# A change to a kernel

A Trainium2 kernel in Tile. Each change is traced through the code before it is run; then its result is given, and at the end why.

## The inputs

From the reference program:

~~~python
D_MODEL = 1024
BATCH = 1
SEQ = 256
DEPTH = 2
HEAD_DIM = 64
ROPE_THETA = 10000.0
RET_HEADS = 4
RET_DK = 64
RET_DV = 64
RET_CHUNK = 128
SWA_Q_HEADS = 6
SWA_KV_HEADS = 2
SWA_WINDOW = 128
SWA_BLOCK = 128
MLA_HEADS = 6
MLA_Q_RANK = 384
MLA_KV_RANK = 256
MLA_NOPE = 64
MLA_ROPE = 32
MLA_V = 64
MLA_BLOCK = 128
RET_W = RET_HEADS * RET_DV
SWA_W = SWA_Q_HEADS * HEAD_DIM
MLA_W = MLA_HEADS * MLA_V
D_MIX = RET_W + SWA_W + MLA_W
IN_SIZES = (
    RET_HEADS * RET_DK,
    RET_HEADS * RET_DK,
    RET_W,
    RET_W,
    SWA_Q_HEADS * HEAD_DIM,
    SWA_KV_HEADS * HEAD_DIM,
    SWA_KV_HEADS * HEAD_DIM,
    MLA_Q_RANK,
    MLA_KV_RANK,
    MLA_ROPE,
)
IN_COLS = sum(IN_SIZES)
N_EXPERTS = 16
N_GROUPS = 4
EXPERTS_PER_GROUP = N_EXPERTS // N_GROUPS
TOP_K = 2
D_EXPERT = 256
DEEPNORM_ALPHA = (2 * DEPTH) ** 0.25
DEEPNORM_BETA = (8 * DEPTH) ** -0.25
LN_EPS = 1e-5
RMS_EPS = 1e-6
NEG_INF = -1e30
kernel_name = "hymba_style_ret_swa_mla_grouped_moe_deepnorm"
def setup_inputs(seed: int = 0) -> dict:
    key = jax.random.key(seed)
    ks = jax.random.split(key, 20)
    f32 = jnp.float32
    nrm = lambda k, shape, s: jax.random.normal(k, shape, f32) * s
    return {
        "x": nrm(ks[0], (BATCH, SEQ, D_MODEL), 1.0),
        "w_in": nrm(ks[1], (DEPTH, D_MODEL, IN_COLS), D_MODEL ** -0.5),
        "ret_gn_w": 1.0 + nrm(ks[2], (DEPTH, RET_W), 0.02),
        "swa_sinks": nrm(ks[3], (DEPTH, SWA_Q_HEADS), 0.5),
        "mla_q_norm_w": 1.0 + nrm(ks[4], (DEPTH, MLA_Q_RANK), 0.02),
        "mla_kv_norm_w": 1.0 + nrm(ks[5], (DEPTH, MLA_KV_RANK), 0.02),
        "mla_w_uq": nrm(ks[6], (DEPTH, MLA_Q_RANK, MLA_HEADS * (MLA_NOPE + MLA_ROPE)), MLA_Q_RANK ** -0.5),
        "mla_w_ukv": nrm(ks[7], (DEPTH, MLA_KV_RANK, MLA_HEADS * (MLA_NOPE + MLA_V)), MLA_KV_RANK ** -0.5),
        "w_out": nrm(ks[8], (DEPTH, D_MIX, D_MODEL), DEEPNORM_BETA * D_MIX ** -0.5),
        "ln1_g": 1.0 + nrm(ks[9], (DEPTH, D_MODEL), 0.02),
        "ln1_b": nrm(ks[10], (DEPTH, D_MODEL), 0.02),
        "router_w": nrm(ks[11], (D_MODEL, N_EXPERTS), D_MODEL ** -0.5),
        "router_bias": nrm(ks[12], (N_EXPERTS,), 0.01),
        "exp_w_gate_up": nrm(ks[13], (DEPTH, N_EXPERTS, D_MODEL, 2 * D_EXPERT), D_MODEL ** -0.5),
        "exp_w_down": nrm(ks[14], (DEPTH, N_EXPERTS, D_EXPERT, D_MODEL), DEEPNORM_BETA * D_EXPERT ** -0.5),
        "ln2_g": 1.0 + nrm(ks[15], (DEPTH, D_MODEL), 0.02),
        "ln2_b": nrm(ks[16], (DEPTH, D_MODEL), 0.02),
    }
def setup_inputs(seed=0):
    import zlib
    import numpy as np
    out = dict(_drawn_inputs(seed))
    spreads = {}
    factors = {'ret_gn_w': 8.0, 'swa_sinks': 8.0, 'mla_q_norm_w': 6.004, 'mla_kv_norm_w': 5.941}
    for name, (base, spread) in spreads.items():
        noise = np.random.default_rng([zlib.crc32(name.encode()), seed]).standard_normal(out[name].shape)
        drawn = base * np.exp(spread * noise) if base else spread * noise
        out[name] = __import__('jax').numpy.asarray(drawn.astype(out[name].dtype))
    for name, factor in factors.items():
        out[name] = (out[name] * factor).astype(out[name].dtype)
    return out
~~~

## The kernel

This version passes the check below. Parts that the changes do not touch are left out, as marked.

~~~python
import math
from contextlib import ExitStack
import numpy as np
import concourse.bass as bass
import concourse.tile as tile
from concourse import mybir
from concourse._compat import with_exitstack
F32 = mybir.dt.float32
F32R = mybir.dt.float32r
BF = mybir.dt.bfloat16
I32 = mybir.dt.int32
AF = mybir.ActivationFunctionType
OP = mybir.AluOpType
AX = mybir.AxisListType
DEPTH, D, S, C = 2, 1024, 256, 2336
NE, F = 16, 256
ALPHA = (2 * DEPTH) ** 0.25
LN_EPS, RMS_EPS = 1e-5, 1e-6
NEG = -1e30
CAP = 32
BIG, PICK = 1e30, 2e30
MLA_SCALE = 96.0 ** -0.5
SWA_SCALE = 0.125
K_COSR, K_SINR, K_COSM, K_SINM, K_CM, K_WIN, K_SLOT, K_KEEP = 0, 128, 256, 320, 384, 640, 896, 928
K_TRI, K_DEC, K_ID, K_N = 928, 1056, 2080, 2208
# ... lines 26 to 28 left out
    def trig(d, oc, os):
        inv = f(10000.0) ** (-np.arange(0, d, 2, dtype=f) / f(d))
        for t in range(2):
            ang = (np.arange(128, dtype=f) + f(128 * t))[:, None] * inv.astype(f)[None, :]
            c, s = np.cos(ang).astype(f), np.sin(ang).astype(f)
            out[:, oc + t * d:oc + (t + 1) * d] = np.concatenate([c, c], 1)
            out[:, os + t * d:os + (t + 1) * d] = np.concatenate([-s, s], 1)
# ... lines 36 to 51 left out
class Arena:
    def __init__(self, n):
        self.segs = [[0, n, 0]]
        self.used = {}
        self.clock = 0
    def take(self, n, top=False):
        fit = [s for s in self.segs if s[1] >= n]
        if not fit:
            return None
        if top:
            s = max(fit, key=lambda s: s[0])
        else:
            low = [s for s in fit if s[0] < LOW]
            after = [s for s in low if s[0] >= self.clock]
            s = (after or low or [min(fit, key=lambda s: s[1])])[0]
            self.clock = s[0] + n
        if top:
            off = s[0] + s[1] - n
        else:
            off = s[0]
            s[0] += n
        s[1] -= n
        if s[1] == 0:
            self.segs.remove(s)
        self.used[off] = n
        return off
    def give(self, off):
        n = self.used.pop(off)
        self.segs.append([off, n, 0])
        self.segs.sort()
        out = []
        for s in self.segs:
            if out and out[-1][0] + out[-1][1] == s[0]:
                out[-1][1] += s[1]
            else:
                out.append(s)
        self.segs = out
class Buf:
    def __init__(self, nc, base, arena, n, name, top=False):
        self.off = arena.take(n, top)
        assert self.off is not None, (name, n, arena.segs)
        self.nc, self.base, self.arena, self.n, self.name, self.t = nc, base, arena, n, name, {}
    def whole(self, dt):
        if dt not in self.t:
            w = 2 if dt == BF else 1
            h = self.nc.alloc_sbuf_tensor_at(self.name + {F32: "", F32R: "_r", BF: "_b"}[dt], [128, self.n * w], dt,
                                             offset=self.base + 4 * self.off)
            self.t[dt] = h.ap()
        return self.t[dt]
    @property
    def ap(self):
        return self.whole(F32)
    def v(self, a=0, b=None, *dims, r=False):
        p = self.whole(F32R if r else F32)[:, a:self.n if b is None else b]
        if len(dims) == 2:
            p = p.rearrange("p (a b) -> p a b", b=dims[1])
        elif len(dims) == 3:
            p = p.rearrange("p (a b c) -> p a b c", b=dims[1], c=dims[2])
        return p
    def part(self, a, b, dt):
        if (a, b, dt) not in self.t:
            h = self.nc.alloc_sbuf_tensor_at(f"{self.name}_{a}_{b}_{dt.name}", [128, (b - a) * (2 if dt == BF else 1)], dt,
                                             offset=self.base + 4 * (self.off + a))
            self.t[a, b, dt] = h.ap()
        return self.t[a, b, dt]
    def free(self):
        self.arena.give(self.off)
    def split(self):
        self.sub = Arena(self.n)
        return self
def f_(ap):
    return ap.bitcast(F32)
def dram(ap, off, dims):
    return bass.AP(tensor=ap.tensor, offset=ap.offset + off, ap=[list(d) for d in dims])
ARENA = 53200
UNIT = 4096
LN1 = "aa", "dd"
SLG = "aa"
HC = "aa", "aa"
OC = 0
OS = 1
LN2 = (("dd", "dd"), ("dd", "dd")), (("dd", "dd"), ("dd", "dd"))
EP = 0
# ... lines 135 to 137 left out
YB = 2
SUBE = "pp", "pp"
SUBN = 1
SUBH = "aa"
EVE = "aaaaaaaa", "adadadad"
LAG = 2
AHEAD = 4
RE = "ppp", "ppp"
NU = 11
LOW = ARENA - NU * UNIT
LIM = (2, 5, 6, 7, 8)
IFH = 2
NYE = 2
@with_exitstack
def hybrid_decoder_kernel(ctx: ExitStack, tc: tile.TileContext, x, w_in, ret_gn_w, swa_sinks,
                          mla_q_norm_w, mla_kv_norm_w, mla_w_uq, mla_w_ukv, w_out, ln1_g, ln1_b,
                          router_w, router_bias, exp_w_gate_up, exp_w_down, ln2_g, ln2_b, const, out,
                          probe=None):
    nc = tc.nc
    psum = ctx.enter_context(tc.tile_pool(name="ps", bufs=1, space=bass.MemoryType.PSUM))
    base = (nc.sbuf_base + 31) // 32 * 32
    nc.alloc_sbuf_tensor("slab", [128, ARENA], F32)
    P = psum.tile([128, 8, 512], F32, name="psum")
    arena = Arena(ARENA)
    nb = [0]
    def alloc(n, name, top=None, within=None):
        if within is not None:
            nb[0] += 1
            return Buf(nc, base + 4 * within.off, within.sub, n, f"{name}_{nb[0]}", True)
        if top is None:
            top = n >= 4096
        nb[0] += 1
        return Buf(nc, base, arena, n, f"{name}_{nb[0]}", top)
    act, dve, pe, gp = nc.scalar, nc.vector, nc.tensor, nc.gpsimd
    def copy(e, o, i):
        return act.activation(o, i, AF.Copy) if e is act else e.tensor_copy(o, i)
    def behind(earlier, *later):
        for i in later:
            tc.add_manual_dep(i.ins, earlier.ins.name, mybir.DependencyInfo(mybir.DependencyClass.NoSync, mybir.DependencyReason.DATA),
                              reason="issue order")
    hb = [None]
    Xb = alloc(2048, "x")
    X = [Xb.part(1024 * t, 1024 * t + 1024, F32) for t in range(2)]
    KB = alloc(K_KEEP, "const")
    IDR = alloc(128, "ident")
# ... lines 183 to 185 left out
    for t in range(2):
        nc.sync.dma_start(X[t], dram(x, 128 * t * D, [[D, 128], [1, D]]))
        if t == 0:
            nc.sync.dma_start(ids.ap, const[:, K_ID:K_ID + 128])
    dve.tensor_copy(idr, ids.ap)
    ids.free()
    def kc(o, n):
        return KB.v(o, o + n)
    def w_src(key):
        kind, l, i = key
        if kind == "in":
            n, o, r = width(i), 0, []
            for c in range(4):
                o = 0
                for c0, m in i:
                    r.append((2 * n * c, 2 * n * c + 2 * n, (2, n), dram(w_in, (l * D + 256 * c) * C + c0, [[C, 128], [128 * C, 2], [1, m]]),
                              slice(o, o + m)))
                    o += m
            return r
        if kind == "u":
            return ([(576 * c, 576 * c + 576, (1, 576), dram(mla_w_uq, (l * 384 + 128 * c) * 576, [[576, 128], [0, 1], [1, 576]]))
                     for c in range(3)] +
                    [(1728 + 768 * c, 2496 + 768 * c, (1, 768),
                      dram(mla_w_ukv, (l * 256 + 128 * c) * 768, [[768, 128], [0, 1], [1, 768]])) for c in range(2)])
        if kind == "out":
            return [(1024 * c, 1024 * c + 1024, (2, 512),
                     dram(w_out, (l * D + 256 * c) * D + 512 * i, [[D, 128], [128 * D, 2], [1, 512]])) for c in OUT_ORDER]
        if kind == "gu":
            g, h = i
            o = (l * NE + 4 * g) * D * 2 * F + 256 * h * 2 * F
            return [(1024 * e, 1024 * e + 1024, (2, 512), dram(exp_w_gate_up, o + e * D * 512, [[512, 128], [128 * 512, 2], [1, 512]]))
                    for e in range(4)]
        g, j = i
        o = (l * NE + 4 * g) * F * D + 512 * j
        return [(2048 * f, 2048 * f + 2048, (4, 512), dram(exp_w_down, o + 128 * f * D, [[D, 128], [F * D, 4], [1, 512]]))
                for f in range(2)]
    B4, B3, B2, B0, B1 = ((2048, 288), (1536, 128)), ((1664, 384),), ((1024, 512),), ((0, 512),), ((512, 512),)
    def width(blk):
        return sum(n for _, n in blk)
    OUT_ORDER = (3, 2, 1, 0)
    stream = []
    for l in range(DEPTH):
        stream += [("in", l, B4), ("in", l, B3), ("u", l, 0), ("in", l, B2), ("in", l, B0), ("in", l, B1),
                   ("out", l, 0), ("out", l, 1)]
        stream += [("gu", l, (0, h)) for h in range(4)]
        for g in range(1, 4):
            stream += ([("gu", l, (g, h)) for h in range(2)] + [("dn", l, (g - 1, j)) for j in range(2)] +
                       [("gu", l, (g, h)) for h in range(2, 4)])
        stream += [("dn", l, (3, j)) for j in range(2)]
    stream.reverse()
    W = {}
    live = [0]
    limit = [2]
    def pump(n=None):
        if n is not None:
            limit[0] = n
        while stream and live[0] < limit[0] * UNIT:
            key = stream.pop()
            b = alloc(UNIT, "w", True)
            live[0] += b.n
            for a, z, dims, src, *cols in w_src(key):
                o = b.part(a, z, F32).rearrange("p (a b) -> p a b", b=dims[1])
                nc.sync.dma_start(o[:, :, cols[0]] if cols else o, src)
            W[key] = b
    def wfree(key):
        b = W.pop(key)
        live[0] -= b.n
        b.free()
        pump()
    pump(LIM[0])
# ... lines 256 to 268 left out
    def hchunk(n):
        i = hstep[0] % 4
        hstep[0] += 1
        return hb[0].v(1024 * i, 1024 * i + n, r=True)
    trb = alloc(64, "tri")
    acc_i = [0]
    mis_i = [0]
    def acc():
        acc_i[0] += 1
        return (acc_i[0] - 1) % 4
    def mis():
        mis_i[0] += 1
        return 4 + (mis_i[0] - 1) % 4
    def transpose(o, i, n=128):
        pe.transpose(o, i, ident[:n, :n] if n != 128 else ident)
    first = [None]
    def load(o, src, after=None):
        i = nc.scalar.dma_start(o, src)
        if after is not None:
            behind(after, i)
    def norm_rows(l, g, b, after=None):
        for j, src in enumerate((g, b)):
            o, i = gbA.part(1024 * j, 1024 * j + 1024, F32), dram(src, l * D, [[0, 128], [1, D]])
            if after is None:
                nc.sync.dma_start(o, i)
            else:
                load(o, i, after)
    SX, GT, SMB = alloc(72, "route2"), alloc(1024, "gt"), alloc(256, "sm")
    MKB = [alloc(8, "mk") for t in range(2)]
# ... lines 298 to 304 left out
    def stat(n):
        if st_i[0] + n > 256:
            st_i[0] = 0
        o = st_i[0]
        st_i[0] += n
        return st.v(o, o + n)
    def rstd(var, eps, n, scale=1.0):
        a, b = stat(n), stat(n)
        dve.tensor_scalar(a, var, scale, eps, op0=OP.mult, op1=OP.add)
        last_pow[0] = gp.tensor_tensor(b, a, mhalf[:, 0:n], op=OP.pow)
        return b
# ... lines 316 to 319 left out
    def ln_stats(t, j, z):
        last_stats[0] = dve.bn_stats(lnst[:, t, 6 * j:6 * j + 6], z)
    class LayerNorm:
        def __init__(self, t, src, how):
            self.t, self.src, self.how = t, src, how
            self.mv = stat(2)
            dve.bn_aggr(self.mv, lnst[:, t].rearrange("p (a b) -> p a b", b=6))
            self.rs = rstd(self.mv[:, 1:2], LN_EPS / ALPHA ** 2, 1)
            self.pow = last_pow[0]
            if "a" in how[0] + how[1]:
                self.nm = stat(1)
                dve.scalar_tensor_tensor(self.nm, self.mv[:, 0:1], -1.0, self.rs, op0=OP.mult, op1=OP.mult)
        def half(self, j):
            js = slice(512 * j, 512 * j + 512)
            return X[self.t][:, js], *(gbA.part(1024 * i, 1024 * i + 1024, F32)[:, js] for i in range(2))
        def first(self):
            for j in range(2):
                o, g, b = self.half(j)
                if self.how[j][0] == "a":
                    act.activation(o, self.src[j], AF.Identity, bias=self.nm, scale=self.rs)
                else:
                    self.firsts = dve.scalar_tensor_tensor(o, self.src[j], self.mv[:, 0:1], g, op0=OP.subtract, op1=OP.mult)
        def second(self, after=None, halves=(0, 1)):
            for j in halves:
                o, g, b = self.half(j)
                if self.how[j][0] == "a":
                    for e, y, op in zip(self.how[j][1:], (g, b), (OP.mult, OP.add)):
                        (gp if e == "p" else dve).tensor_tensor(o, o, y, op=op)
                else:
                    i = dve.scalar_tensor_tensor(o, o, self.rs, b, op0=OP.mult, op1=OP.add)
                    if after is not None:
                        behind(after, i)
                    self.seconds = i
    def norm_of(t):
        mv = stat(2)
        dve.bn_aggr(mv, lnst[:, t].rearrange("p (a b) -> p a b", b=6))
        rs = rstd(mv[:, 1:2], LN_EPS, 1)
        nm = stat(1)
        gp.tensor_scalar(nm, mv[:, 0:1], rs, -1.0, op0=OP.mult, op1=OP.mult)
        return mv, rs, nm
    def normalize(t, how, mv, rs, nm):
        for j in range(2):
            z = X[t][:, 512 * j:512 * j + 512]
            if how[j] == "a":
                act.activation(z, z, AF.Identity, bias=nm, scale=rs)
            else:
                dve.tensor_scalar(z, z, mv[:, 0:1], rs, op0=OP.subtract, op1=OP.mult)
# ... lines 367 to 383 left out
    def split_w(b, o, n, h=None, e=None, after=None):
        h = hchunk(n) if h is None else h
        w, wl = b.part(o, o + n, F32), b.part(o, o + n, F32R)
        first[0] = act.activation(h, w, AF.Copy)
        i = (e or dve).tensor_tensor(wl, w, f_(h), op=OP.subtract)
        if after is not None:
            behind(after, i)
        last_split[0] = i
        return h, wl
    last_split = [None]
    early = []
    def mm3(o, xh, xl, wh, wl, first, last):
        pe.matmul(o, xh, wh, start=first, stop=False)
        pe.matmul(o, xh, wl, start=False, stop=False)
        pe.matmul(o, xl, wh, start=False, stop=last)
    def rope(o, i, cos, sin, nh, d):
        h = d // 2
        t2 = alloc(nh * d, "rope")
        tv = t2.v(0, None, nh, d)
        cb = cos[:, None, :].to_broadcast([128, nh, d])
        for s in range(2):
            dve.tensor_mul(tv[:, :, s * h:s * h + h], i[:, :, h - s * h:d - s * h],
                           sin[:, None, s * h:s * h + h].to_broadcast([128, nh, h]))
        dve.tensor_mul(o, i, cb)
        gp.tensor_tensor(o, o, tv, op=OP.add)
        t2.free()
    def mixers(l):
        if hb[0] is None:
            hb[0] = alloc(4096, "h")
        XHL = alloc(4096, "xT")
        XH, XL = XHL.v(0, 2048, 8, 256, r=True), XHL.v(2048, 4096, 8, 256, r=True)
# ... lines 415 to 422 left out
            def products(t, k):
                h, lo = hs[k // 2]
                wh, wl = (y[:, (k % 2) * n:(k % 2 + 1) * n] for y in (h, lo))
                mm3(P[:, banks[t], :n], XH[:, k, 128 * t:128 * t + 128], XL[:, k, 128 * t:128 * t + 128], wh, wl, k == 0, k == 7)
# ... lines 427 to 453 left out
        def rms(t, p, n, dst):
            junk = alloc(n, "junk")
            ss = stat(1)
            act.activation(junk.ap, p, AF.Square, accum_out=ss)
            rs = rstd(ss, RMS_EPS, 1, 1.0 / n)
            act.activation(dst, p, AF.Copy, scale=rs)
            junk.free()
        SV = alloc(256, "sv")
        sv = SV.v(0, None, 2, 128)
        CKV = alloc(512, "ckv")
        ckv = CKV.v(0, None, 2, 256)
        KPE = alloc(64, "kpe")
        kpe = KPE.v(0, None, 2, 32)
        def ev4(t, p):
            rms(t, p[:, 0:256], 256, ckv[:, t])
            copy(dve, sv[:, t], p[:, 288:416])
            rope(kpe[:, t:t + 1], p[:, 256:288][:, None, :], kc(K_COSM + 32 * t, 32), kc(K_SINM + 32 * t, 32), 1, 32)
        def ev3(c, p):
            g = gq[:, c:c + 1]
            act.activation(cqH[:, c], p, AF.Copy, scale=g)
            dve.scalar_tensor_tensor(cqL[:, c], p, g, f_(cqH[:, c]), op0=OP.mult, op1=OP.subtract)
            act.activation(sq[:, c], p, AF.Square)
# ... lines 476 to 489 left out
        FRONT = alloc(4096, "front").split()
        CT = alloc(2560, "cT", within=FRONT)
        cqH, cqL = CT.v(0, 768, 3, 256, r=True), CT.v(768, 1536, 3, 256, r=True)
        ckH, ckL = CT.v(1536, 2048, 2, 256, r=True), CT.v(2048, 2560, 2, 256, r=True)
        Q = alloc(1152, "mq", within=FRONT)
# ... lines 495 to 505 left out
        LAT = alloc(4096, "latent").split()
        KT = alloc(1536, "kT", within=LAT)
# ... lines 508 to 522 left out
        SQT = alloc(768, "sqT")
        sqT = SQT.v(0, None, 3, 256)
        kvv = zpad.v(0, None, 4, 256)
        def ev2(c, p):
            if c < 3:
                copy(act if c % 2 else dve, sqT[:, c], p)
                return
            for kv in range(2):
                for u in range(2):
                    copy(act if u else dve, kvv[64 * u:64 * u + 64, 2 * kv + u], p[64 * kv:64 * kv + 64])
        project_T(B2, ev2)
        wu = W[("u", l, 0)]
        V = alloc(768, "mv", within=LAT)
# ... lines 536 to 568 left out
        QT = alloc(1536, "qT", within=LAT)
# ... lines 570 to 577 left out
        MIX = alloc(4096, "mixT")
# ... lines 579 to 619 left out
        def latent(pr):
            banks = [mis(), mis()]
            for u in range(2):
                h, b = 2 * pr + u, banks[u]
                pe.matmul(P[:, b, 0:128], qT[:96, h, 0:128], kT[:96, h, 0:128], start=True, stop=True)
                pe.matmul(P[:, b, 128:384], qT[:96, h, 128:256], kT[:96, h, :], start=True, stop=True)
            attend(5 + pr, [P[:, b, 0:128] for b in banks], [P[:, b, 128:384] for b in banks], banks, kc(K_CM, 256), MLA_SCALE,
                   lambda u, t: v[:, t, 2 * pr + u, :])
        def window(pr):
            banks = [mis(), mis()]
            kvs = [(2 * pr + u) // 3 for u in range(2)]
            for t in range(2):
                n = 128 * (t + 1)
                kk = kvv[:, 2 * kvs[0]:2 * kvs[0] + 2, 0:n] if kvs[0] == kvs[1] else kvv[:, 0:4:3, 0:n]
                pe.matmul(P[:, banks[t], 0:2 * n], sqT[:, pr, 128 * t:128 * t + 128], kk, start=True, stop=True)
            attend(2 + pr, [P[:, banks[0], 128 * u:128 * u + 128] for u in range(2)],
                   [P[:, banks[1], 256 * u:256 * u + 256] for u in range(2)], banks, kc(K_WIN, 256), SWA_SCALE,
                   lambda u, t: sv[:, t, 64 * kvs[u]:64 * kvs[u] + 64], 2 * pr)
# ... lines 638 to 649 left out
        RQK = alloc(1024, "rqk")
        rqk = RQK.v(0, None, 2, 512)
        def ev0(t, p):
            rope(rqk[:, t].rearrange("p (h d) -> p h d", d=64), p.rearrange("p (h d) -> p h d", d=64),
                 kc(K_COSR + 64 * t, 64), kc(K_SINR + 64 * t, 64), 8, 64)
# ... lines 655 to 659 left out
        RV = alloc(512, "rv")
        rv = RV.v(0, None, 2, 256)
        RG = alloc(512, "rg")
        rg = RG.v(0, None, 2, 256)
        def ev1(t, p):
            copy(act, rv[:, t], p[:, 0:256])
            th = alloc(256, "tanh")
            act.activation(th.ap, p[:, 256:512], AF.Tanh, scale=0.5)
            dve.scalar_tensor_tensor(th.ap, th.ap, 1.0, p[:, 256:512], op0=OP.add, op1=OP.mult)
            dve.scalar_tensor_tensor(rg[:, t], th.ap, 0.5, gnb.ap, op0=OP.mult, op1=OP.mult)
            th.free()
        DEC = alloc(1024, "dec")
# ... lines 672 to 675 left out
        RKT = alloc(512, "rkT")
# ... lines 677 to 687 left out
        RO = alloc(512, "ro")
        ro = RO.v(0, None, 2, 256)
        ATs = []
        for pr in range(2):
            AT = alloc(768, "AT")
# ... lines 693 to 732 left out
        R = Routing(l)
        R.guard = guard
        order = (6, 7, 5, 4, 2, 3, 0, 1)
        hs = {}
        def split_out(j, n):
            c = OUT_ORDER[n]
            h, lo = split_w(W[("out", l, j)], 1024 * c, 1024,
                            hb2.part(3072 - 1024 * n, 4096 - 1024 * n, F32R) if j else hb[0].v(1024 * n, 1024 * n + 1024, r=True))
            for i in range(2):
                hs[j, 2 * c + i] = h[:, 512 * i:512 * i + 512], lo[:, 512 * i:512 * i + 512]
        def outp(t, j, part):
            bk = 2 * t + j
            for k in order[4 * part:4 * part + 4]:
                mm3(P[:, bk, :], mH[:, k, 128 * t:128 * t + 128], mL[:, k, 128 * t:128 * t + 128],
                    hs[j, k][0], hs[j, k][1], k == order[0], k == order[-1])
        def residue(t, j):
            z = X[t][:, 512 * j:512 * j + 512]
            dve.scalar_tensor_tensor(z, z, ALPHA, P[:, 2 * t + j, :], op0=OP.mult, op1=OP.add)
            ln_stats(t, j, z)
# ... lines 752 to 770 left out
        R.xg = alloc(4096, "xg")
# ... lines 772 to 787 left out
        R.YEB = alloc(4096, "ye")
        limit[0] = LIM[4]
        wfree(("out", l, 1))
        return R
    class Routing:
        def __init__(self, l):
# ... lines 794 to 798 left out
            self.OHb = alloc(1024, "oh", within=self.unit)
            self.oh = self.OHb.v(0, None, 2, 512, r=True)
            self.XH = [alloc(1024, "x1H", within=self.unit) for t in range(2)]
            self.TH = [alloc(256, "th", within=self.unit) for t in range(2)]
            self.ATS = [alloc(256, "aT", within=self.unit) for t in range(2)]
            self.XT = alloc(512, "x1T")
            self.x1 = [[self.XH[t].whole(F32R), Xb.part(1024 * t, 1024 * t + 1024, F32R)] for t in range(2)]
            self.SM = [SMB.v(128 * t, 128 * t + 128) for t in range(2)]
            self.MK = [y.whole(BF) for y in MKB]
# ... lines 808 to 812 left out
        def bank(self, banks=None):
            if banks:
                self.bk = list(banks)
            self.bk.append(self.bk.pop(0))
            return self.bk[-1]
        def turn(self, t, j):
            self.x1T = self.XT.v(0, None, 4, 128)
            b = 2 + j if t else 4 + j
            for a in range(4):
                transpose(P[:, b, 128 * a:128 * a + 128], X[t][:, 512 * j + 128 * a:512 * j + 128 * a + 128])
            copy(act if HC[t][j] == "a" else dve, self.x1T, P[:, b].rearrange("p (a b) -> p a b", b=128))
        def products(self, t, j):
            for k in range(4 * j, 4 * j + 4):
                pe.matmul(P[:, 0 if t else 6, 0:16], self.x1T[:, k - 4 * j], rwg[:, k, 0:16], start=k == 0, stop=k == 7)
        def choose(self, t):
            m = self.SM[t]
# ... lines 829 to 842 left out
            gv, mb = m[:, 56:68], m[:, 68:92]
            dve.tensor_reduce(gv[:, 0:4], pr6, axis=AX.X, op=OP.max)
            t8 = m[:, 92:100]
            dve.max(t8, gv[:, 0:11])
            g2, m2 = m[:, 32:43], m[:, 32:54]
            dve.match_replace(g2, t8, gv[:, 0:11], PICK)
            dve.scalar_tensor_tensor(mb[:, 0:16].rearrange("p (g a) -> p g a", a=4),
                                     g2[:, 0:4][:, :, None].to_broadcast([128, 4, 4]), BIG, b4, op0=OP.subtract, op1=OP.min)
            u8 = m[:, 100:108]
            dve.max(u8, mb[:, 0:22])
            dve.match_replace(m2, u8, mb[:, 0:22], PICK)
            dve.tensor_scalar(self.MK[t], m2[:, 0:16], PICK, None, op0=OP.is_equal)
            self.norm = mv, rs, nm
        def rank(self, t):
            oh, mk = self.oh, self.MK[t]
            sc = self.SM[t][:, 0:16]
            mv, rs, nm = self.norm
            b = 2 if t else 7
            pe.matmul(P[:, b, 0:16], trib, mk, start=True, stop=True)
            q = self.qs[:, 16 * t:16 * t + 16]
            dve.scalar_tensor_tensor(q, P[:, b, 0:16], 1.0, mk, op0=OP.add, op1=OP.mult)
            dve.tensor_tensor(oh[:, t].rearrange("p (e s) -> p e s", s=CAP),
                              q[:, :, None].to_broadcast([128, 16, CAP]),
                              kc(K_SLOT, CAP)[:, None, :].to_broadcast([128, 16, CAP]), op=OP.is_equal)
            ssum = stat(1)
            gate = self.gate(t)
            dve.scalar_tensor_tensor(gate, sc, 1.0, mk, op0=OP.mult, op1=OP.mult, accum_out=ssum)
            dve.reciprocal(ssum, ssum)
            dve.tensor_scalar(gate, gate, ssum, None, op0=OP.mult)
            dve.scalar_tensor_tensor(self.gex[:, t], q, float(CAP), gate, op0=OP.is_gt, op1=OP.mult)
            normalize(t, LN1[t], mv, rs, nm)
            x1 = self.x1[t]
            for j in range(2):
                jj = slice(512 * j, 512 * j + 512)
                copy(gp if SUBH[t] == "p" else act, x1[0][:, jj], X[t][:, jj])
                (gp if SUBE[t][j] == "p" else dve).tensor_tensor(x1[1][:, jj], X[t][:, jj], f_(x1[0][:, jj]), op=OP.subtract)
        def gate(self, t):
            return self.SM[t][:, 112:128]
        def slots(self, t):
            oh = self.oh
            b = self.bank()
            for g in range(4):
                pe.matmul(P[:, b, 4 * g:4 * g + 4], f_(oh[:, t, 128 * g:128 * g + 128]), self.gate(t)[:, 4 * g:4 * g + 4],
                          start=True, stop=True)
            for e in range(4):
                q = slice(32 * e, 32 * e + 32)
                act.activation(self.gsp[q, t], P[q, b, e:16:4], AF.Copy, scale=0.5 / ALPHA)
            b = self.bank()
            for g in range(4):
                transpose(P[:, b, 128 * g:128 * g + 128], f_(oh[:, t, 128 * g:128 * g + 128]))
            copy(act if SLG[t] == "a" else dve, self.gt[:, t], P[:, b])
        def gather(self, i, t, ks, banks=None):
            if 0 in ks:
                self.bk = banks or ([0, 1, 2, 3] if t else [1, 5, 6, 7])
            xg = self.gathered(t, 8, 256)
            x1 = self.x1[t]
            for k in ks:
                b = self.bank()
                for p in range(2):
                    pe.matmul(P[:, b, 0:256], x1[p][:, 128 * k:128 * k + 128], self.oh[:, t, 256 * i:256 * i + 256],
                              start=p == 0, stop=p == 1)
                g, c = par.v(5 + k, 6 + k), par.v(13 + k, 14 + k)
                if EVE[i or t][k] == "a":
                    act.activation(xg[:, k], P[:, b, 0:256], AF.Identity, scale=g, bias=c)
                else:
                    dve.tensor_scalar(xg[:, k], P[:, b, 0:256], g, c, op0=OP.mult, op1=OP.add)
        def gathered(self, t, *dims):
            p = self.xg.part(2048 * t, 2048 * t + 2048, F32)
            if len(dims) == 2:
                return p.rearrange("p (a b) -> p a b", b=dims[1])
            return p.rearrange("p (a b c) -> p a b c", b=dims[1], c=dims[2])
        def restore(self, t):
            h, lo = self.x1[t]
            e = [gp if y == "p" else dve for y in RE[t]]
            e[0].tensor_tensor(X[t], f_(lo), f_(h), op=OP.add)
            e[1].tensor_tensor(X[t], X[t], gbA.part(0, 1024, F32), op=OP.mult)
            e[2].tensor_tensor(X[t], X[t], gbA.part(1024, 2048, F32), op=OP.add)
    def experts(R):
        l = R.l
        xg = [R.gathered(t, 8, 8, 32) for t in range(2)]
        YE = {(t, j): [R.YEB.part(1024 * (2 * t + j) + 512 * i, 1024 * (2 * t + j) + 512 * i + 512, F32R) for i in range(2)]
              for t in range(2) for j in range(2)}
        def gate_up(g, t, h):
            w = [W[("gu", l, (g, h))].part(1024 * e, 1024 * e + 1024, F32) for e in range(4)]
            for k in range(2):
                for e in range(4):
                    pe.matmul(P[32 * e:32 * e + 32, 4 + t, :], xg[t][:, 2 * h + k, 4 * (g % 2) + e], w[e][:, 512 * k:512 * k + 512],
                              start=h == 0 and k == 0, stop=h == 3 and k == 1, skip_group_check=True)
            if t:
                wfree(("gu", l, (g, h)))
            if h == 3:
                th = R.TH[t].ap
                act.activation(th, P[:, 4 + t, 0:256], AF.Tanh, scale=0.5)
                dve.scalar_tensor_tensor(th, th, 1.0, P[:, 4 + t, 0:256], op0=OP.add, op1=OP.mult)
                dve.scalar_tensor_tensor(th, th, R.gsp[:, t, g:g + 1], P[:, 4 + t, 256:512], op0=OP.mult, op1=OP.mult)
        def turn(t, b):
            for f in range(2):
                transpose(P[:, b, 128 * f:128 * f + 128], R.TH[t].v(128 * f, 128 * f + 128))
            copy(act, R.ATS[t].ap, P[:, b, 0:256])
        def down(g, t, j, b):
            w = [W[("dn", l, (g, j))].part(2048 * f, 2048 * f + 2048, F32) for f in range(2)]
            for f in range(2):
                for e in range(4):
                    pe.matmul(P[32 * e:32 * e + 32, b, :], R.ATS[t].v(128 * f + 32 * e, 128 * f + 32 * e + 32),
                              w[f][:, 512 * e:512 * e + 512], start=f == 0, stop=f == 1, skip_group_check=True)
            ys = YE[t, j]
            act.activation(ys[0], P[:, b, :], AF.Copy)
            last_ye[0] = dve.tensor_sub(ys[1], P[:, b, :], f_(ys[0]))
            if t:
                wfree(("dn", l, (g, j)))
        def combine(g, t, j):
            for i in range(2):
                pe.matmul(P[:, 2 * t + j, :], R.gt[:, t, 128 * g:128 * g + 128], YE[t, j][i],
                          start=g == 0 and i == 0, stop=g == 3 and i == 1, skip_group_check=True)
        def parts(t, j):
            z = X[t][:, 512 * j:512 * j + 512]
            hl = [(R.XH[j].part(512 * i, 512 * i + 512, F32R) if t else
                   gbA.part(1024 * j + 512 * i, 1024 * j + 512 * i + 512, F32R)) for i in range(2)]
            act.activation(hl[0], z, AF.Copy)
            dve.tensor_sub(hl[1], z, f_(hl[0]))
            return hl
        def residual(t, j, hl):
            for y in hl:
                pe.matmul(P[:, 2 * t + j, :], idr, y, start=False, stop=False, skip_group_check=True)
        gate_up(0, 0, 0)
        gate_up(0, 0, 1)
        gate_up(0, 0, 2)
        R.slots(0)
        R.rank(1)
        qm, qmx = stat(1), stat(1)
        dve.tensor_reduce(qm, R.qs, axis=AX.X, op=OP.max)
        gate_up(0, 0, 3)
        R.gather(0, 1, range(8))
        b = R.bank()
        transpose(P[0:1, b, 0:128], qm)
        dve.tensor_reduce(qmx[0:1], P[0:1, b, 0:128], axis=AX.X, op=OP.max)
        qi = stat(1).bitcast(I32)
        dve.tensor_copy(qi[0:1], qmx[0:1])
        R.slots(1)
        for h in range(4):
            gate_up(0, 1, h)
        def downs(g, t):
            for j in range(2):
                down(g, t, j, 6 + j)
        for g in range(1, 4):
            if g == 3:
                ovf = nc.values_load(qi[0:1, 0:1])
                with tc.If(ovf > CAP):
                    overflow(l, R.gex, OV)
                hl = {(t, j): parts(t, j) for t in range(2) for j in range(2)}
            gate_up(g, 0, 0)
            gate_up(g, 0, 1)
            if g == 2:
                R.gather(1, 1, range(8), [6, 7])
                R.OHb.free()
                OV = alloc(1024, "ov", within=R.unit)
                for t in range(2):
                    R.restore(t)
            for t in range(2):
                turn(t, 6 + t)
            if g > 1:
                for t in range(2):
                    for j in range(2):
                        combine(g - 2, t, j)
            if g == 3:
                for t in range(2):
                    for j in range(2):
                        residual(t, j, hl[t, j])
                norm_rows(l, ln2_g, ln2_b)
            gate_up(g, 1, 0)
            downs(g - 1, 0)
            gate_up(g, 0, 2)
            if g < 3:
                downs(g - 1, 1)
            gate_up(g, 1, 1)
            gate_up(g, 0, 3)
            if g == 1:
                R.gather(1, 0, range(8), [0, 1, 2, 3])
            gate_up(g, 1, 2)
            gate_up(g, 1, 3)
        downs(2, 1)
        R.xg.free()
        for t in range(2):
            turn(t, 4 + t)
        for t in range(2):
            for j in range(2):
                combine(2, t, j)
        def finish(j, t):
            down(3, t, j, 4 + j if t else 6 + j)
            combine(3, t, j)
            ln_stats(t, j, P[:, 2 * t + j, :])
        def norm(t):
            return LayerNorm(t, [P[:, 2 * t + i, :] for i in range(2)], LN2[l][t])
        last = l + 1 == DEPTH
        def ahead(m, e, after=None):
            if not last:
                if hb[0] is None:
                    hb[0] = alloc(4096, "h")
                n = 2 * width(B4)
                for i in range(m):
                    early.append(split_w(W["in", l + 1, B4], n * len(early), n, None, e, after))
        for t in range(2):
            finish(0, t)
        ahead(E0, dve)
        finish(1, 0)
        n0 = norm(0)
        n0.first()
        if not last:
            n0.second(halves=(0,))
            ahead(E1, gp, n0.pow)
        finish(1, 1)
        if last:
            i = last_stats[0]
        else:
            behind(n0.seconds, last_ye[0])
            n0.second(last_ye[0], halves=(1,))
        n1 = norm(1)
        if not last and E1:
            behind(last_split[0], n1.pow)
        if last:
# ... lines 1063 to 1067 left out
        R.guard.__exit__(None, None, None)
        R.YEB.free()
        R.unit.free()
        acc_i[0] = 0
    def overflow(l, gex, weights):
        x1T = gbA.part(0, 1024, F32).rearrange("p (k c) -> p k c", c=128)
        w, wd = (weights.part(512 * i, 512 * i + 512, F32) for i in range(2))
        th, a_, at = (gbA.part(1024 + 256 * i, 1280 + 256 * i, F32) for i in range(3))
        for t in range(2):
            for g in range(2):
                for a in range(4):
                    transpose(P[:, 6, 128 * a:128 * a + 128], X[t][:, 128 * (4 * g + a):128 * (4 * g + a) + 128])
                copy(act, x1T[:, 4 * g:4 * g + 4], P[:, 6].rearrange("p (a b) -> p a b", b=128))
            for e in range(NE):
                for k in range(8):
                    nc.sync.dma_start(w, dram(exp_w_gate_up, ((l * NE + e) * D + 128 * k) * 512, [[512, 128], [1, 512]]))
                    pe.matmul(P[:, 6, :], x1T[:, k], w, start=k == 0, stop=k == 7)
                act.activation(th, P[:, 6, 0:256], AF.Tanh, scale=0.5)
                dve.scalar_tensor_tensor(th, th, 1.0, P[:, 6, 0:256], op0=OP.add, op1=OP.mult)
                dve.scalar_tensor_tensor(a_, th, 0.5 / ALPHA, P[:, 6, 256:512], op0=OP.mult, op1=OP.mult)
                dve.tensor_scalar(a_, a_, gex[:, t, e:e + 1], None, op0=OP.mult)
                for f in range(2):
                    transpose(P[:, 7, 128 * f:128 * f + 128], a_[:, 128 * f:128 * f + 128])
                copy(act, at, P[:, 7, 0:256])
                for f in range(2):
                    for j in range(2):
                        nc.sync.dma_start(wd, dram(exp_w_down, ((l * NE + e) * F + 128 * f) * D + 512 * j,
                                                      [[D, 128], [1, 512]]))
                        pe.matmul(P[:, 2 * t + j, :], at[:, 128 * f:128 * f + 128], wd, start=False, stop=False,
                                  skip_group_check=True)
    trib = trb.whole(BF)
    for t in range(2):
        for c in (60, 84):
            dve.memset(SMB.v(128 * t + c, 128 * t + c + 8), BIG)
    for l in range(DEPTH):
        R = mixers(l)
        if probe is not None and probe(tc, nc, l, "mix", X, out):
            return
        experts(R)
        if probe is not None and probe(tc, nc, l, "moe", X, out):
            return
    for t in range(2):
        for j in range(2):
            nc.sync.dma_start(dram(out, 128 * t * D + 512 * j, [[D, 128], [1, 512]]), X[t][:, 512 * j:512 * j + 512])
_INS = ["x", "w_in", "ret_gn_w", "swa_sinks", "mla_q_norm_w", "mla_kv_norm_w", "mla_w_uq", "mla_w_ukv", "w_out",
        "ln1_g", "ln1_b", "router_w", "router_bias", "exp_w_gate_up", "exp_w_down", "ln2_g", "ln2_b"]
def kernel(**inputs):
    import concourse.bacc as _bacc
# ... lines 1116 to 1118 left out
    for name in _INS:
        a = np.ascontiguousarray(inputs[name])
        arrays[f"in_{name}_dram"] = a
        args.append(nc.dram_tensor(f"in_{name}_dram", a.shape, mybir.dt.from_np(a.dtype), kind="ExternalInput").ap())
    arrays["in_const_dram"] = constants()
    args.append(nc.dram_tensor("in_const_dram", (128, K_N), F32, kind="ExternalInput").ap())
    o = nc.dram_tensor("out_0_dram", (1, S, D), F32, kind="ExternalOutput").ap()
# ... lines 1126 to 1130 left out
~~~

## The check

Each version is built for the chip and then run in the instruction-level simulator with its race detector on. The run must end, and the outputs must be finite and agree with the reference within bounds. A version can fail by a data race, a semaphore race, a deadlock, NaN or inf, wrong values, a read of memory that it has not written, or a refusal by the build. The simulator fills memory that was never written with NaN and refuses most reads of bytes that still belong to an earlier tile. Tile gives a tile its slot at its first write; tiles of one tag take their slots in the order in which the code first writes them, while other ready work may be reordered; a deadlock over slots is found when the kernel is built.

## Change 1, to the kernel above

~~~diff
--- before.py
+++ after.py
@@ -59,7 +59,7 @@
         if not fit:
             return None
         if top:
-            s = max(fit, key=lambda s: s[0])
+            s = max(fit, key=lambda s: (s[1] == n, s[0]))
         else:
             low = [s for s in fit if s[0] < LOW]
             after = [s for s in low if s[0] >= self.clock]
@@ -211,14 +211,12 @@
             return [(1024 * c, 1024 * c + 1024, (2, 512),
                      dram(w_out, (l * D + 256 * c) * D + 512 * i, [[D, 128], [128 * D, 2], [1, 512]])) for c in OUT_ORDER]
         if kind == "gu":
-            g, h = i
-            o = (l * NE + 4 * g) * D * 2 * F + 256 * h * 2 * F
-            return [(1024 * e, 1024 * e + 1024, (2, 512), dram(exp_w_gate_up, o + e * D * 512, [[512, 128], [128 * 512, 2], [1, 512]]))
-                    for e in range(4)]
-        g, j = i
+            g, k = i
+            o = (l * NE + 4 * g) * D * 2 * F + 128 * k * 2 * F
+            return [(0, 2048, (4, 512), dram(exp_w_gate_up, o, [[512, 128], [D * 512, 4], [1, 512]]))]
+        g, j, f = i
         o = (l * NE + 4 * g) * F * D + 512 * j
-        return [(2048 * f, 2048 * f + 2048, (4, 512), dram(exp_w_down, o + 128 * f * D, [[D, 128], [F * D, 4], [1, 512]]))
-                for f in range(2)]
+        return [(0, 2048, (4, 512), dram(exp_w_down, o + 128 * f * D, [[D, 128], [F * D, 4], [1, 512]]))]
     B4, B3, B2, B0, B1 = ((2048, 288), (1536, 128)), ((1664, 384),), ((1024, 512),), ((0, 512),), ((512, 512),)
     def width(blk):
         return sum(n for _, n in blk)
@@ -227,11 +225,13 @@
     for l in range(DEPTH):
         stream += [("in", l, B4), ("in", l, B3), ("u", l, 0), ("in", l, B2), ("in", l, B0), ("in", l, B1),
                    ("out", l, 0), ("out", l, 1)]
-        stream += [("gu", l, (0, h)) for h in range(4)]
+        stream += [("gu", l, (0, k)) for k in range(8)]
         for g in range(1, 4):
-            stream += ([("gu", l, (g, h)) for h in range(2)] + [("dn", l, (g - 1, j)) for j in range(2)] +
-                       [("gu", l, (g, h)) for h in range(2, 4)])
-        stream += [("dn", l, (3, j)) for j in range(2)]
+            stream += [("gu", l, (g, k)) for k in range(2)] + [("dn", l, (g - 1, 0, f)) for f in range(2)]
+            late = [("dn", l, (g - 1, 1, f)) for f in range(2)]
+            stream += [("gu", l, (g, k)) for k in range(2, 4)] + (late if g < 3 else [])
+            stream += [("gu", l, (g, k)) for k in range(4, 8)] + (late if g == 3 else [])
+        stream += [("dn", l, (3, j, f)) for j in range(2) for f in range(2)]
     stream.reverse()
     W = {}
     live = [0]
@@ -239,9 +239,12 @@
     def pump(n=None):
         if n is not None:
             limit[0] = n
-        while stream and live[0] < limit[0] * UNIT:
+        while stream:
+            n = UNIT // 2 if stream[-1][0] in ("gu", "dn") else UNIT
+            if live[0] + n > limit[0] * UNIT or not any(s[1] >= n for s in arena.segs):
+                break
             key = stream.pop()
-            b = alloc(UNIT, "w", True)
+            b = alloc(n, "w", True)
             live[0] += b.n
             for a, z, dims, src, *cols in w_src(key):
                 o = b.part(a, z, F32).rearrange("p (a b) -> p a b", b=dims[1])
@@ -922,15 +925,15 @@
         xg = [R.gathered(t, 8, 8, 32) for t in range(2)]
         YE = {(t, j): [R.YEB.part(1024 * (2 * t + j) + 512 * i, 1024 * (2 * t + j) + 512 * i + 512, F32R) for i in range(2)]
               for t in range(2) for j in range(2)}
-        def gate_up(g, t, h):
-            w = [W[("gu", l, (g, h))].part(1024 * e, 1024 * e + 1024, F32) for e in range(4)]
-            for k in range(2):
+        def gate_up(g, t, *ks):
+            for k in ks:
+                w = W[("gu", l, (g, k))].part(0, 2048, F32)
                 for e in range(4):
-                    pe.matmul(P[32 * e:32 * e + 32, 4 + t, :], xg[t][:, 2 * h + k, 4 * (g % 2) + e], w[e][:, 512 * k:512 * k + 512],
-                              start=h == 0 and k == 0, stop=h == 3 and k == 1, skip_group_check=True)
-            if t:
-                wfree(("gu", l, (g, h)))
-            if h == 3:
+                    pe.matmul(P[32 * e:32 * e + 32, 4 + t, :], xg[t][:, k, 4 * (g % 2) + e], w[:, 512 * e:512 * e + 512],
+                              start=k == 0, stop=k == 7, skip_group_check=True)
+                if t:
+                    wfree(("gu", l, (g, k)))
+            if 7 in ks:
                 th = R.TH[t].ap
                 act.activation(th, P[:, 4 + t, 0:256], AF.Tanh, scale=0.5)
                 dve.scalar_tensor_tensor(th, th, 1.0, P[:, 4 + t, 0:256], op0=OP.add, op1=OP.mult)
@@ -940,16 +943,16 @@
                 transpose(P[:, b, 128 * f:128 * f + 128], R.TH[t].v(128 * f, 128 * f + 128))
             copy(act, R.ATS[t].ap, P[:, b, 0:256])
         def down(g, t, j, b):
-            w = [W[("dn", l, (g, j))].part(2048 * f, 2048 * f + 2048, F32) for f in range(2)]
             for f in range(2):
+                w = W[("dn", l, (g, j, f))].part(0, 2048, F32)
                 for e in range(4):
                     pe.matmul(P[32 * e:32 * e + 32, b, :], R.ATS[t].v(128 * f + 32 * e, 128 * f + 32 * e + 32),
-                              w[f][:, 512 * e:512 * e + 512], start=f == 0, stop=f == 1, skip_group_check=True)
+                              w[:, 512 * e:512 * e + 512], start=f == 0, stop=f == 1, skip_group_check=True)
+                if t:
+                    wfree(("dn", l, (g, j, f)))
             ys = YE[t, j]
             act.activation(ys[0], P[:, b, :], AF.Copy)
             last_ye[0] = dve.tensor_sub(ys[1], P[:, b, :], f_(ys[0]))
-            if t:
-                wfree(("dn", l, (g, j)))
         def combine(g, t, j):
             for i in range(2):
                 pe.matmul(P[:, 2 * t + j, :], R.gt[:, t, 128 * g:128 * g + 128], YE[t, j][i],
@@ -964,14 +967,12 @@
         def residual(t, j, hl):
             for y in hl:
                 pe.matmul(P[:, 2 * t + j, :], idr, y, start=False, stop=False, skip_group_check=True)
-        gate_up(0, 0, 0)
-        gate_up(0, 0, 1)
-        gate_up(0, 0, 2)
+        gate_up(0, 0, *range(6))
         R.slots(0)
         R.rank(1)
         qm, qmx = stat(1), stat(1)
         dve.tensor_reduce(qm, R.qs, axis=AX.X, op=OP.max)
-        gate_up(0, 0, 3)
+        gate_up(0, 0, 6, 7)
         R.gather(0, 1, range(8))
         b = R.bank()
         transpose(P[0:1, b, 0:128], qm)
@@ -979,19 +980,21 @@
         qi = stat(1).bitcast(I32)
         dve.tensor_copy(qi[0:1], qmx[0:1])
         R.slots(1)
-        for h in range(4):
-            gate_up(0, 1, h)
-        def downs(g, t):
-            for j in range(2):
-                down(g, t, j, 6 + j)
+        gate_up(0, 1, *range(8))
+        def both(g, *ks):
+            for k in ks:
+                for t in range(2):
+                    gate_up(g, t, k)
+        def downs(g, j):
+            for t in range(2):
+                down(g, t, j, 6 + t)
         for g in range(1, 4):
             if g == 3:
                 ovf = nc.values_load(qi[0:1, 0:1])
                 with tc.If(ovf > CAP):
                     overflow(l, R.gex, OV)
                 hl = {(t, j): parts(t, j) for t in range(2) for j in range(2)}
-            gate_up(g, 0, 0)
-            gate_up(g, 0, 1)
+            gate_up(g, 0, 0, 1)
             if g == 2:
                 R.gather(1, 1, range(8), [6, 7])
                 R.OHb.free()
@@ -1009,26 +1012,26 @@
                     for j in range(2):
                         residual(t, j, hl[t, j])
                 norm_rows(l, ln2_g, ln2_b)
-            gate_up(g, 1, 0)
+            gate_up(g, 1, 0, 1)
             downs(g - 1, 0)
-            gate_up(g, 0, 2)
+            both(g, 2, 3)
             if g < 3:
                 downs(g - 1, 1)
-            gate_up(g, 1, 1)
-            gate_up(g, 0, 3)
+            both(g, 4, 5)
             if g == 1:
+                gate_up(1, 0, 6, 7)
                 R.gather(1, 0, range(8), [0, 1, 2, 3])
-            gate_up(g, 1, 2)
-            gate_up(g, 1, 3)
+                gate_up(1, 1, 6, 7)
+            else:
+                both(g, 6, 7)
+        R.xg.free()
         downs(2, 1)
-        R.xg.free()
         for t in range(2):
             turn(t, 4 + t)
-        for t in range(2):
-            for j in range(2):
+        for j in range(2):
+            for t in range(2):
                 combine(2, t, j)
-        def finish(j, t):
-            down(3, t, j, 4 + j if t else 6 + j)
+        def finish(t, j):
             combine(3, t, j)
             ln_stats(t, j, P[:, 2 * t + j, :])
         def norm(t):
@@ -1041,15 +1044,19 @@
                 n = 2 * width(B4)
                 for i in range(m):
                     early.append(split_w(W["in", l + 1, B4], n * len(early), n, None, e, after))
-        for t in range(2):
-            finish(0, t)
+        down(3, 0, 0, 6)
+        down(3, 0, 1, 7)
+        down(3, 1, 0, 4)
+        finish(0, 0)
+        finish(0, 1)
         ahead(E0, dve)
-        finish(1, 0)
         n0 = norm(0)
         n0.first()
         if not last:
             n0.second(halves=(0,))
             ahead(E1, gp, n0.pow)
+        down(3, 1, 1, 5)
+        finish(1, 0)
         finish(1, 1)
         if last:
             i = last_stats[0]
~~~

### Trace

1. Hunks in order.
- `Arena.take`: a top allocation prefers an exact-size hole.
- `w_src`: "gu" keyed (g,k), "dn" keyed (g,j,f), one DMA of 2048 words each.
- `stream`: new order of these keys.
- `pump`: half units for gu/dn; stops when over the limit or when no segment fits.
- `gate_up`: per k, bank 4+t, `wfree` inside the k loop.
- `down`: per-f weights, `wfree` inside the f loop.
- Group 0 calls regrouped.
- `both` added; `downs(g, j)` loops over t, bank 6+t.
- Loop body reordered; `R.xg.free()` moved before `downs(2, 1)`; `combine(2)` order swapped.
- Tail: `finish(t, j)` loses its `down`; four explicit `down(3, ...)` calls.

2. Addresses. gu: `o = (l*NE+4g)*D*512 + 128*k*512`, dims `[[512,128],[D*512,4],[1,512]]`. Partition p is row 128k+p, the middle dim is the expert, landing in a [128,4,512] view. `w[:, 512*e:512*e+512]` selects expert e, paired with `xg[t][:, k, ...]`, where old `2*h+k` was the same chunk index. Last case l=1, g=3, k=7, e=3: expert 31, rows 896..1023, in bounds. dn keeps the old source per f, now at offset 0, and `part(0, 2048, F32)` is the cached tensor the DMA wrote. The indices agree.

3. Accumulation flags. Bank 4+t: `start=k == 0` on each quadrant e, `stop=k == 7`. For every g and t the calls cover k=0..7 once, ascending: g=1 gives (0,1), both(2,3), both(4,5), (6,7). Does anything touch banks 4 or 5 while a group is open? `turn(t, 6+t)` and `downs` use 6 and 7, `combine` uses 0..3, the g=1 gather uses [0,1,2,3] before any `combine`. For group 0 the positions of `slots`, `rank` and `gather` against k are unchanged: h=0..2 equals k=0..5.

4. TH, ATS and YE. `if 7 in ks` writes `TH[t]` of group g, after `turn` at the top of trip g has read group g-1. `ATS[t]` holds group g-1 through both `downs(g-1, j)`; for g=3 `downs(2, 1)` precedes `turn(t, 4+t)`. `YE[t,j]` is written for all four pairs per group, and `combine(g-2)` in trip g precedes `downs(g-1, ·)`. Bank 6+t is reused for j=1 after the copy and subtract of j=0 read it; these are accesses to the tracked tile `P`. The data flow holds.

5. xg reuse at g=1. `R.gather(1, 0, ...)` overwrites `xg[0]`; the last reader `gate_up(1, 0, 6, 7)` is placed before it. `xg[1]` is overwritten at g=2 after `gate_up(1, 1, 6, 7)` and before `gate_up(2, 1, 0, 1)`. `R.xg.free()` follows `both(3, 6, 7)`, the final reader, so the earlier free is safe.

6. Tail banks. `turn(t, 4+t)` copies out of banks 4 and 5. `down(3,0,0,6)`, `down(3,0,1,7)`, `down(3,1,0,4)`, later `down(3,1,1,5)`: the same bank per (t,j) as before. `finish(0,0)`, `finish(0,1)` close banks 0 and 1 before `norm(0)`; `finish(1,0)`, `finish(1,1)` close banks 2 and 3 before `norm(1)`. `combine(3,t,j)` reads `YE[t,j]` after its `down`, and `combine(2,·)` read the older values first. `last_ye[0]` at `behind(n0.seconds, last_ye[0])` belongs to `down(3,1,1,5)`, as in the old code, where it came from `finish(1,1)`. The edge order seconds(half 0), subtract, seconds(half 1) is program order and forms no cycle.

7. Is every `W` key present when read? The value of `limit` after `LIM[3]` is set in omitted lines; `limit[0] = LIM[4]` = 8 units, 16 halves, is printed before `wfree(("out", l, 1))`. That pump finds live at most 16 halves. Stream: gu(0,0..7), gu(1,0..1), dn(0,0,·), gu(1,2..3), dn(0,1,·), gu(1,4..7). Group 0 needs 8 halves together, equal to the old 4 units. `gate_up(0,1,...)` frees all 8 with a pump each. Trip g: `gate_up(g,0,0,1)` needs two keys, freed in `gate_up(g,1,0,1)`; then dn(g-1,0,·), gu 2..3, dn(g-1,1,·), gu 4..7, which matches stream order. For g=3 `late` follows gu(3,4..7), matching `downs(2,1)` after the loop. Nothing is held beyond two halves in the loop.

8. Tail keys. `down(3,0,0)`, `down(3,0,1)` hold four halves without a free. `ahead(E0, dve)` needs `W["in", l+1, B4]`, a full unit. After `downs(2,1)` only dn(3) of this layer's keys is live, with 4 halves, so the limit admits B4 and five more units. Does a 4096-word segment exist? `R.xg.free()` returns one just before `downs(2,1)`, but B4 arrives earlier, once dn(3) is placed and the two halves of gu(3,0) and gu(3,1) are freed, since `wfree` calls pump.

9. Fragmentation: can a direct `alloc(4096)` hit `assert self.off is not None`? The top region has NU=11 units: the weight limit 8, plus xg, YEB and `R.unit`. `R.YEB = alloc(4096)` comes before the limit rises to 8. Earlier gu halves are taken in pairs from the top of the highest segment: where that segment is one freed unit, the first half leaves an exact 2048 hole, which the new key fills next. In the loop, halves are freed and refilled by exact fit. At the end, `if hb[0] is None: alloc(4096, "h")` in `ahead` competes with pumped units. After the last half is loaded, freed halves merge. At `ahead(E0)` in layer 0 dn(3,0,·) is free and dn(3,1,·) is live. Top count in halves: 22, less YEB 2, `R.unit` 2, dn(3,1) 2, leaves 16; weight units may take up to 14 (B4, B3, u, B2, B0, B1, out 0), leaving 2 halves. Are these adjacent? `pump` stops only on the limit or when no 4096 segment remains, so it greedily eats contiguous space. If 7 units were placed, the remaining two halves are the leftovers and may be apart; if fewer were placed, no 4096 segment remains anywhere, low region included.

10. Weighing step 9. The fit test scans all segments, so the low region (`LOW` = 53200−45056 = 8144 words, holding x, constants and others) may also be consumed by a half. Whether `hb[0]` is None at that point is decided in omitted lines; the unit count 8+3=11 leaves no room for it during the experts. In the last pump, at `wfree(("dn",l,(3,0,1)))`, live after the free decides: 2 halves plus units ≤ 16 admits 7 units. Since dn(3,0,0) and dn(3,0,1) are pumped consecutively, they may sit adjacent, but exact-fit holes scatter over many frees. Initial pairs are unit-aligned, and frees and loads both go in pairs: each single free is refilled at once by the next key, so consecutive even/odd keys inherit the two halves of one freed pair, the offset of 16 being even. Alignment persists, so pairs merge into whole units. With live at 4 halves the limit admitted 6 units; freeing dn(3,0,0) gives 3+12+2=17 > 16, no pump; freeing dn(3,0,1) admits a seventh, 16 in total. Weights then fill 8 units and the xg unit's worth remains: exactly one whole unit for "h". The count closes.

11. Reuse of freed bytes. A freed half is rewritten by a DMA traced after its last matmul reader, since `wfree` follows the e loop with t=1 and t=0 came earlier in each case. No manual semaphores are added or removed, and the operands keep their dtypes and engines.

12. Weighing. No printed line shows a fault in values, banks or order. The riskiest place is the 4096-word `alloc` of "h" in `ahead` and the later mixer buffers under half-unit packing; pairing by `(s[1] == n, s[0])` and the test `live[0] + n > limit[0] * UNIT` leave one whole unit. A build refusal for space is the remaining possibility. A pass is expected.

Verdict before the run: it passes the check (chance of passing: 77 in 100).

### Result

The version passed the check.

## Why change 1 passed

A near version read memory that it had not written, or went out of bounds:

~~~text
RuntimeError: Attempt to read data for sbuf tensor w_51_1408 (id: 189) accessed memory that's potentially conflicting with
  - w_51_0_2048_float32_637 (line 113, id: 94)
~~~

From that version to this one:

~~~diff
--- before.py
+++ after.py
@@ -928,5 +928,5 @@
         def gate_up(g, t, *ks):
             for k in ks:
-                w = W[("gu", l, (g, k))].ap
+                w = W[("gu", l, (g, k))].part(0, 2048, F32)
                 for e in range(4):
                     pe.matmul(P[32 * e:32 * e + 32, 4 + t, :], xg[t][:, k, 4 * (g % 2) + e], w[:, 512 * e:512 * e + 512],
@@ -945,5 +945,5 @@
         def down(g, t, j, b):
             for f in range(2):
-                w = W[("dn", l, (g, j, f))].ap
+                w = W[("dn", l, (g, j, f))].part(0, 2048, F32)
                 for e in range(4):
                     pe.matmul(P[32 * e:32 * e + 32, b, :], R.ATS[t].v(128 * f + 32 * e, 128 * f + 32 * e + 32),
~~~

The change could most easily have broken at the new reads of the half-unit weight buffers. `pump` writes each one through `b.part(a, z, F32)`, and `w_src` now returns the range `(0, 2048, ...)` for both "gu" and "dn". `gate_up` and `down` read with `part(0, 2048, F32)`. `part` caches under `(a, b, dt)`, so reader and DMA use one tensor.

The near version read `.ap`. That calls `whole(F32)`, which caches under `dt` alone and allocates a second tensor over the same bytes, named `self.name` with an empty suffix. The message shows this pair: the read tensor is `w_51_1408`, and the conflicting one is `w_51_0_2048_float32_637`, whose name follows the `f"{self.name}_{a}_{b}_{dt.name}"` pattern of `part`. No printed line writes the weights under the plain name. The message does not say whether `w_51` is a gate-up or a down buffer; it is likely gate-up, since `gate_up` reads first.

The rule comes from the code and the message: bytes must be read under the tensor that wrote them, otherwise the simulator refuses most reads of them, as here. Whether the matmul would wait for the DMA on a chip is not run.

The trace in hindsight. Step 2 decided it: "`part(0, 2048, F32)` is the cached tensor the DMA wrote". It gave this one clause and did not rank it as the main risk.

Step 10 counts rightly in "freeing dn(3,0,0) gives 3+12+2=17 > 16, no pump; freeing dn(3,0,1) admits a seventh". With 4 halves and 6 units live, 16, the first free leaves 15 and 15+2=17 is refused; the second leaves 14 and 14+2=16 is admitted. The numbers hold.

Steps 7, 9 and 10 rested on left-out lines (earlier limits, the state of `hb[0]`, `E0`), and the alignment of pairs in step 10 was argued, not enumerated. The pass settles key availability and space for this build.

To carry over. When a change reshapes a buffer that can be viewed under several tensor names over the same bytes, check that each new read reaches the same tensor as the DMA that fills it, here through the same accessor and arguments.
